# A change to a kernel

A Trainium2 kernel in raw Bass. Each change is traced through the code before it is run; then its result is given, and at the end why.

## The inputs

From the reference program:

~~~python
D_MODEL = 1024
BATCH = 1
SEQ = 256
DEPTH = 1
HG_HEADS = 8
HG_KEY_DIM = 128
HG_VAL_DIM = D_MODEL // HG_HEADS
HG_KEY = HG_HEADS * HG_KEY_DIM
HG_VAL = HG_HEADS * HG_VAL_DIM
HG_CHUNK = 64
SG_GROUPS = 8
SG_GROUP_DIM = 64
SG_WIDTH = SG_GROUPS * SG_GROUP_DIM
SG_CHUNK = 128
FFN_HIDDEN = ((8 * D_MODEL // 3 + 255) // 256) * 256
PLE_DIM = 256
EPS = 1e-6
IN_SPLITS = (HG_KEY, HG_KEY, HG_KEY, HG_VAL, HG_VAL, SG_WIDTH, SG_WIDTH, D_MODEL, D_MODEL)
N_IN = HG_KEY * 3 + HG_VAL * 2 + SG_WIDTH * 2 + D_MODEL * 2
DEPTH_2 = 2
N_MIXERS = 2
FOURIER_GROUPS = 4
FOURIER_GROUP_DIM = D_MODEL // FOURIER_GROUPS
RET_HEADS = 4
RET_QK_DIM = D_MODEL // RET_HEADS
RET_V_DIM = 2 * RET_QK_DIM
RET_CHUNK = 128
ROPE_BASE = 10000.0
D_FF = -(-8 * D_MODEL // (3 * 256)) * 256
_drawn_inputs = setup_inputs
def setup_inputs(seed=0):
    out = dict(first_inputs(seed))
    for name, value in second_inputs(seed + 1).items():
        if name != "x":
            out[name + "_2"] = value
    return out
def setup_inputs(seed=0):
    import zlib
    import numpy as np
    out = dict(_drawn_inputs(seed))
    spreads = {}
    factors = {'sg_b': 2.684,
     'sg_ln_b': 5.742,
     'b_ada_2': 6.359,
     'norm_mix_g_2': 8.0,
     'norm_ffn_g_2': 8.0,
     'final_norm_g_2': 2.824,
     'b_ada_final_2': 4.281}
    for name, (base, spread) in spreads.items():
        noise = np.random.default_rng([zlib.crc32(name.encode()), seed]).standard_normal(out[name].shape)
        drawn = base * np.exp(spread * noise) if base else spread * noise
        out[name] = __import__('jax').numpy.asarray(drawn.astype(out[name].dtype))
    for name, factor in factors.items():
        out[name] = (out[name] * factor).astype(out[name].dtype)
    return out
~~~

## The kernel

This version passes the check below. Parts that the changes do not touch are left out, as marked.

~~~python
from contextlib import ExitStack
import concourse.bass as bass
from concourse import mybir
F32 = mybir.dt.float32
F32R = mybir.dt.float32r
U8 = mybir.dt.uint8
ALU = mybir.AluOpType
ACT = mybir.ActivationFunctionType
AX = mybir.AxisListType
P = 128
S = 256
TT = S // P
D = 1024
# ... lines 14 to 19 stand in the diff
RH = 4
RV = 512
EPS = 1e-6
# ... lines 23 to 25 left out
RAW = 3
WS = 4
GROUPS = FT // 2
# ... lines 29 to 40 left out
BANKS = 4
# ... lines 42 to 63 left out
ORDER = stream_order()
AT_RAW = {c: n for n, c in enumerate(ORDER)}
# ... lines 66 to 72 left out
def plan_psum():
    use, u = {}, 0
    for name, n in [("zu", 1), ("zv", 1), ("qa", 1), ("fa", 1), ("ba", 1), ("zi", 2), ("zg", 2),
                    ("qb", 1), ("fb", 1), ("bb", 1), ("ga", 2), ("gb", 2), ("wb", 2), ("wa", 2),
                    ("wout", 2), ("ffn0", GROUPS), ("down0", 2), ("pleg", 2),
                    ("fo", 2), ("ffn1", GROUPS), ("down1", 2), ("rva", 2), ("rq", 2), ("rk", 2), ("rvb", 2),
# ... lines 79 to 81 left out
    jobs, release, split, counts, splits, k = {}, [], {}, {}, 0, 0
    table = [("norm0", 4, "split"), ("rstd", 1, "rows_read"), ("sgu", 2, "sgu_read"), ("pa", 16, "p_copied"),
             ("offa", 2, "off_copied"), ("pva", 2, "pv_read"), ("tb", 2, "split"), ("pb", 16, "p_copied"),
             ("offb", 2, "off_copied"), ("pvb", 2, "pv_read"), ("ta", 4, "split"),
             ("tm", 4, "split"), ("norm1", 2, "norm"), ("ple", 4, "ple_read"), ("norm1b", 2, "norm"),
# ... lines 87 to 92 stand in the diff
             ("h2", GROUPS, "split"), ("rows3", 2, "row_copied"), ("rows4", 2, "row_copied"), ("rows5", 2, "row_copied")]
    for name, n, kind in table:
        jobs[name] = k
        for _ in range(n):
            if kind in ("norm", "split"):
                split[k] = splits
                splits += 1
            half = (k - jobs[name]) % 2
            sem = {"norm": ("norm_read", "norm_act")[half], "split": "lo_done"}.get(kind, kind)
# ... lines 102 to 108 stand in the diff
USE, JOB, RELEASE, SPLIT = plan_psum()
def tile_job(name, t, half=0):
    if name == "norm0":
        return JOB[name] + 2 * half + t
    return (JOB[name + "b"] if name in ("norm1", "norm2") and t else JOB[name] + 2 * t) + half
PIECES = 4
FINE = 2
def pieces_done(n):
    return n + 1 + (PIECES - 1) * min(n + 1, FINE)
RQ = {}
# ... lines 119 to 126 left out
def program(nc, stream, x, pT, cols, rows, sg_wT, masks, ident, dft, rot, decay, out):
    with ExitStack() as ctx:
        base = (nc.sbuf_base + 255) // 256 * 256
        def sb(name, kb, shape, dt=F32):
            return nc.alloc_sbuf_tensor_at(name, shape, dt, offset=int(base + kb * 1024))
        raw = sb("raw", 0, [P, RAW, 2048])
        w_hi = sb("w_hi", 24, [P, WS, 2048], F32R)
        w_lo = sb("w_lo", 56, [P, WS, 2048], F32R)
        ht = [sb("ht_hi", 96, [P, KT, S], F32R), sb("ht_lo", 104, [P, KT, S], F32R)]
# ... lines 136 to 142 left out
        mod = sb("mod", 173.875, [P, 112])
        moda = sb("moda", 174.375, [P, 5, 8])
# ... lines 145 to 150 left out
        hb = sb("hb", 181.25, [P, 2, 512])
# ... lines 152 to 177 left out
        prow = sb("prow", 185.25, [P, 2, D])
        praw = sb("praw", 193.25, [P, 2, S])
        pt = [sb("pt_hi", 195.25, [P, 2, S], F32R), sb("pt_lo", 197.25, [P, 2, S], F32R)]
        dg = sb("dg", 88, [P, KT, P], F32R)
# ... lines 182 to 192 stand in the diff
        vr_lo = [sb(f"vr_lo{gr}", at, [P, TT, RV], F32R) for gr, at in enumerate((152, 181.25, 164, 168))]
        ar_hi = sb("ar_hi", 144, [P, RH, 2, S], F32R)
        ar_lo = sb("ar_lo", 88, [P, RH, 2, S], F32R)
        yr = [sb("yr0", 120, [P, RH * RV]), sb("yr1", 88, [P, RH * RV])]
        gg = sb("gg", 185.25, [P, TT, RH * RV])
        dt = sb("dt", 88, [P, RH, 2, S])
        rt = sb("rt", 205.25, [P, 2, S])
        rab = sb("rab", 164, [P, 2, 4, S])
        gsig = sb("gsig", 118, [P, TT, D])
        plex = sb("plex", 199.25, [P, TT, D])
        outb = sb("outb", 185.25, [P, TT, D])
        gfin = sb("gfin", 193.25, [P, D])
        pair = [ctx.enter_context(nc.psum_tensor(f"pair{i}", [P, 2, 512], F32)) for i in range(2)]
        tp = [ctx.enter_context(nc.psum_tensor(f"tp{i}", [P, 512], F32)) for i in range(BANKS)]
        warm = tp[BANKS - 1]
        sems = {}
        def sem(name):
            if name not in sems:
                sems[name] = ctx.enter_context(nc.semaphore(name))
            return sems[name]
        landed = [sem(f"landed{i}") for i in range(RAW)]
# ... lines 214 to 220 left out
        raw_done = sem("raw_done")
        hi_done = sem("hi_done")
# ... lines 223 to 225 left out
        tp_done = sem("tp_done")
        t_hi = sem("t_hi")
        lo_done = sem("lo_done")
        norm_read = sem("norm_read")
# ... lines 230 to 274 left out
        x_half = sem("x_half")
        cs_hi = sem("cs_hi")
# ... lines 277 to 283 stand in the diff
        v_hi = sem("v_hi")
        ar_his = sem("ar_his")
        ar_done = sem("ar_done")
        def colv(name, i, n=1):
# ... lines 288 to 295 stand in the diff
            if value > 0:
                eng.wait_ge(s, value)
        def wait_evac(eng, use):
            eng.wait_ge(evac[use % 2], use // 2 + 1)
        def wait_landed(eng, n):
            eng.wait_ge(landed[n % RAW], 16 * (n // RAW + (n % RAW > 1)))
        block = ctx.enter_context(nc.Block())
        @block.sync
        def _(sp):
            def piece(n, q, sem):
                part = slice(q * 512, (q + 1) * 512)
                sp.dma_start(raw[:, n, part], stream[n][:, part]).then_inc(sem[q], 16)
# ... lines 308 to 313 left out
            sp.dma_start(raw[:, 2, :], stream[2]).then_inc(landed[2], 16)
            for n in range(RAW, NRAW):
                sp.wait_ge(raw_done, pieces_done(n - RAW))
                sp.dma_start(raw[:, n % RAW, :], stream[n]).then_inc(landed[n % RAW], 16)
# ... lines 318 to 322 left out
        def _(pool):
# ... lines 324 to 332 left out
            pool.wait_ge(hi_done, pieces_done(2))
# ... lines 334 to 336 left out
            pool.wait_ge(hi_done, pieces_done(5))
            pool.dma_start(crow[:], rows[4:5, :].to_broadcast([P, D])).then_inc(crow_in, 16)
            pool.dma_start(hgrow[:].rearrange("p a b -> p (a b)"), rows[1:2, :].to_broadcast([P, D])).then_inc(hg_in, 16)
# ... lines 340 to 343 left out
            pool.wait_ge(tp_done, JOB["ta"] + 4)
            pool.dma_start(prow[:].rearrange("p a b -> p (a b)"),
                           rows[2:4, :].rearrange("(o a) b -> o (a b)", o=1).to_broadcast([P, 2 * D])).then_inc(prow_in, 16)
            for t in range(TT):
                pool.wait_ge(tp_done, JOB["tm"] + 2 * t + 2)
                pool.dma_start(xres[:, t, :], x[:, t, :]).then_inc(x_again[t], 16)
            pool.wait_ge(merged, 2)
            pool.dma_start(praw[:], pT).then_inc(p_in, 16)
            rsqrt(RQ["mix"], 4)
            rsqrt(RQ["ffn"], 2)
            pool.wait_ge(w_used, W0["down0"] + GROUPS)
            pool.dma_start(csr[:], dft).then_inc(dft_in, 16)
            rsqrt(RQ["norm2"], 2)
            rsqrt(RQ["norm3"], 2)
            pool.wait_ge(tp_done, JOB["rows1"] + 2)
            pool.dma_start(dt[:], decay).then_inc(decay_in, 16)
            pool.dma_start(rt[:], rot).then_inc(rot_in, 16)
# ... lines 361 to 365 left out
        def _(pe):
            def passes(a, b):
                return [(a[1], b[0]), (a[0], b[0]), (a[0], b[1])]
            wsp = (w_hi, w_lo)
            def wait_chunk(w):
                pe.wait_ge(raw_done, pieces_done(AT_RAW["w", w]))
# ... lines 372 to 374 left out
            def claim(k):
                if k >= BANKS:
                    name, value = RELEASE[k - BANKS]
                    pe.wait_ge(sem(name), value)
            def wide_first(w, use, c):
                pe.wait_ge(hi_done, pieces_done(w))
# ... lines 381 to 402 left out
            def feat(w, use, c):
                pe.wait_ge(hi_done, pieces_done(w))
# ... lines 405 to 473 left out
            def outer_by_halves(w, use, src, before, after, middle):
                def part(c, t, half):
# ... lines 476 to 499 left out
            def outer_by_pieces(w, n, use, src, before, after):
                def part(c, t, a0, b0, dst, first=0):
# ... lines 502 to 562 left out
            def wait_split(name, n):
                pe.wait_ge(lo_done, SPLIT[JOB[name]] + n)
# ... lines 565 to 581 left out
            def down(name, jobs, after, last=False):
                before = {(0, 0): lambda: wait_split(jobs, GROUPS - 3),
# ... lines 584 to 737 left out
            for name in ("qa", "fa", "ba"):
                for c in range(2):
# ... lines 740 to 744 left out
                    if name == "ba" and c == 0:
                        pe.wait_ge(ln_done, 2)
                        pe.wait_ge(sgu_in, 48)
                        for j in range(2):
# ... lines 749 to 754 left out
                            mm.then_inc(tp_done, 1)
# ... lines 756 to 773 left out
            outer(W0["wa"], 4, USE["wa"], tiles(gt),
                  before={(0, 0): lambda: wait_split("ta", 1), (2, 0): lambda: wait_split("ta", 2),
# ... lines 776 to 778 left out
            outer(W0["wout"], 4, USE["wout"], tiles(ht),
                  before={(0, 0): lambda: wait_split("tm", 2), (0, 1): lambda: wait_split("tm", 4)},
# ... lines 781 to 785 left out
            outer_by_halves(W0["pleg"], USE["pleg"], tiles(ht),
                            before=(lambda: wait_split("tx", 2), lambda: wait_split("tx", 4)),
                            after=turn_tile("tx", xres, 1, x_ready, 4), middle=turn_halves("norm2", xn, 0, 1, 3))
            pe.wait_ge(cs_done, 1)
            def features(name, t, normed):
                for gr in range(4):
# ... lines 792 to 794 left out
                    claim(k)
                    for d in range(2):
                        for n, (a, b) in enumerate(passes(ht, cs)):
                            mm = pe.matmul(tp[k % BANKS][:, 0:2 * HALF].rearrange("p (a b) -> p a b", a=2),
                                           a[:, 2 * gr + d, t * P:(t + 1) * P],
# ... lines 800 to 829 stand in the diff
                                       (GROUPS - 3, 1): turn_tile("norm4", xn, 0, xn_done, 7)})
            turned_head(W0["rva"], USE["rva"], turn_tile("norm4", xn, 1, xn_done, 8), "norm4")
# ... lines 832 to 834 left out
            for c in range(4):
# ... lines 836 to 838 left out
                if c:
                    for hd in ((), (0,), (1, 2), (3,))[c]:
# ... lines 841 to 846 left out
                        mm.then_inc(tp_done, 1)
# ... lines 848 to 852 left out
            for c in range(8):
# ... lines 854 to 858 left out
                if c < RH:
                    for t in range(TT):
# ... lines 861 to 867 left out
                        mm.then_inc(tp_done, 1)
                elif c > RH:
                    turn_head(c - RH - 1)
            outer(W0["ro"], 8, USE["ro"], tiles(gt),
                  before={(0, 0): lambda: wait_split("ty", 2), (2, 0): lambda: wait_split("ty", 4),
# ... lines 873 to 878 left out
        def _(act):
# ... lines 880 to 882 left out
            def split_hi(w):
# ... lines 884 to 889 left out
                sc.activation(w_hi[:, w % WS, :], raw[:, n % RAW, :], ACT.Copy).then_inc(hi_done, 1)
            def tick(w):
                split_hi(w + WS)
            def pair_ready(w):
                at_least(act, w_used, w + 1)
            def evacuate(dst, use, func, scale=1.0, last=True):
                ins = sc.activation(dst, pair[use % 2][:], func, scale=scale)
                if last:
                    ins.then_inc(evac[use % 2], 1)
            def hi(k, dst, src=None):
                if src is None:
                    at_least(act, tp_done, k + 1)
                    src = tp[k % BANKS][:]
                sc.activation(dst, src, ACT.Copy).then_inc(t_hi, 1)
# ... lines 904 to 906 left out
            def norm_scaled(name, t, scale, shift, dst, half=1):
                k = tile_job(name, t, half)
                act.wait_ge(tp_done, k + 1)
                if k in SPLIT:
                    at_least(act, lo_done, SPLIT[k] - 1)
                for m in range(4):
                    f = 4 * half + m
                    ins = sc.activation(dst[:, m * P:(m + 1) * P], tp[k % BANKS][:, m * P:(m + 1) * P], ACT.Identity,
                                        scale=scale[:, f:f + 1], bias=0.0 if shift is None else shift[:, f:f + 1])
                ins.then_inc(sem(RELEASE[k][0]), 1)
            def norm_hi(name, t, half):
                k = tile_job(name, t, half)
                act.wait_ge(sem(RELEASE[k][0]), RELEASE[k][1])
# ... lines 920 to 1001 left out
            def scaled_hi(t, half):
                k = tile_job("norm0", t, half)
                act.wait_ge(tp_done, k + 1)
                for m in range(4):
                    f = 4 * half + m
                    ins = sc.activation(hx[0][:, f, t * P:(t + 1) * P], tp[k % BANKS][:, m * P:(m + 1) * P], ACT.Identity,
# ... lines 1008 to 1011 left out
            def scaled_gelu(dst, use):
                act.wait_ge(rstd_done, RQ["norm0"] + 2)
                for t in range(TT):
                    ins = sc.activation(dst[:, t, :], pair[use % 2][:, t, :], ACT.Gelu, scale=st[:, RQ["norm0"] + t, 2, 0:1])
# ... lines 1016 to 1043 left out
            def head_gates(half):
# ... lines 1045 to 1070 left out
                sc.activation(kb[:], pair[USE[b] % 2][:].rearrange(as4, b=2), ACT.Sigmoid, scale=-1.0).then_inc(evac[USE[b] % 2], 1)
# ... lines 1072 to 1113 left out
            def embedded(n):
                k = JOB["ple"] + n
                act.wait_ge(tp_done, k + 1)
                sc.activation(plex[:, n // 2, n % 2 * 512:(n % 2 + 1) * 512], tp[k % BANKS][:],
                              ACT.Copy).then_inc(sem("ple_read"), 1)
# ... lines 1119 to 1122 left out
            sc.activation(pt[0][:], praw[:], ACT.Copy).then_inc(pt_hi, 1)
# ... lines 1124 to 1145 left out
            turned_tile("tx", ht, 0)
# ... lines 1147 to 1149 left out
            turned_tile("tx", ht, 1)
            act.wait_ge(dft_in, 16)
            act.wait_ge(x_ready, 4)
            sc.activation(cs[0][:], csr[:], ACT.Copy).then_inc(cs_hi, 1)
            w = W0["pleg"] + 3
            def dft_his(name, t, groups):
# ... lines 1156 to 1162 stand in the diff
            act.wait_ge(half_ready, 5)
            sc.activation(gsig[:, 0, :].rearrange("p (a b) -> p a b", a=2), pair[USE["pleg"] % 2][:],
                          ACT.Sigmoid).then_inc(evac[USE["pleg"] % 2], 1)
            norm_squares(RQ["norm2"], 0, 5)
            norm_his("norm2", 0, moda[:, 0, :], mod[:, 0:8], early=True)
# ... lines 1168 to 1171 left out
            dft_his("dft1", 0, (0,))
            act.wait_ge(x_half, 1)
            sc.activation(xn[:, 1, 0:512], xres[:, 1, 0:512], ACT.Square,
                          accum_out=st[:, RQ["norm2"] + 1, 0, 1:2]).then_inc(x_half, 1)
            dft_his("dft1", 0, (1,))
            act.wait_ge(x_ready, 6)
            sc.activation(xn[:, 1, 512:D], xres[:, 1, 512:D], ACT.Square,
                          accum_out=st[:, RQ["norm2"] + 1, 0, 0:1]).then_inc(ss_done, 1)
            dft_his("dft1", 0, (2, 3))
# ... lines 1181 to 1197 stand in the diff
            for w in range(W0["down1"], W0["down1"] + GROUPS - 4):
                if w == W0["down1"] + 4:
# ... lines 1200 to 1203 left out
            boundary(W0["down1"] + GROUPS - 1, RQ["norm4"], "norm4", 9, moda[:, 2, :], mod[:, 48:56])
            def values(name, gr):
# ... lines 1206 to 1208 left out
                sc.activation(vr_hi[:, :, gr * RV:(gr + 1) * RV], pair[(USE[name] + c) % 2][:], ACT.Copy).then_inc(v_hi, 1)
# ... lines 1210 to 1214 left out
            def score_his(heads):
                for hd in heads:
                    act.wait_ge(sem("sc_read"), hd + 1)
                    sc.activation(ar_hi[:, hd, :, :], dt[:, hd, :, :], ACT.Copy).then_inc(ar_his, 1)
# ... lines 1219 to 1257 left out
        def _(dve):
            v = nc.vector
            steps = [0]
            def link(ins):
                steps[0] += 1
                ins.then_inc(step, 1)
# ... lines 1264 to 1266 left out
            whi32 = as_f32(w_hi[:])
            ht32, gt32, tt32 = as_f32(ht[0][:]), as_f32(gt[0][:]), as_f32(tt[0][:])
            def split_lo(w):
                if w >= NW:
                    return
                n = AT_RAW["w", w]
                dve.wait_ge(hi_done, pieces_done(w))
                v.tensor_tensor(w_lo[:, w % WS, :], raw[:, n % RAW, :], whi32[:, w % WS, :],
                                ALU.subtract).then_inc(raw_done, 1)
            def ada(a):
                n = AT_RAW["a", a]
                wait_landed(dve, n)
                for half in range(2):
                    src = raw[:, n % RAW, half * D:(half + 1) * D]
# ... lines 1281 to 1286 stand in the diff
                    ada(ADA_STATIC[w])
            def ready(use, t, w, halves):
# ... lines 1289 to 1292 left out
            def mean(q):
                dve.wait_ge(ss_done, SS[q])
                v.tensor_scalar(st[:, q, 1, 0:1], st[:, q, 0, 0:1], 1.0 / D, EPS, ALU.mult, ALU.add).then_inc(ms_done, 1)
# ... lines 1296 to 1298 left out
            def two(a):
# ... lines 1300 to 1305 left out
            def scaled(name, t, scale, shift, dst, half=0):
                k = tile_job(name, t, half)
                dve.wait_ge(tp_done, k + 1)
                if k in SPLIT:
                    at_least(dve, lo_done, SPLIT[k] - 1)
                for m in range(4):
                    f = 4 * half + m
                    ins = v.tensor_scalar(dst[:, m * P:(m + 1) * P], tp[k % BANKS][:, m * P:(m + 1) * P],
                                          scale[:, f:f + 1], None if shift is None else shift[:, f:f + 1],
                                          ALU.mult, *(() if shift is None else (ALU.add,)))
                ins.then_inc(sem(RELEASE[k][0]), 1)
            def norm_lo(name, t, half):
                k = tile_job(name, t, half)
                dve.wait_ge(t_hi, SPLIT[k] + 1)
                where = (slice(None), slice(4 * half, 4 * half + 4), slice(t * P, (t + 1) * P))
                v.tensor_tensor(ht[1][where], hb[:, k % 2, :].rearrange("p (k s) -> p k s", k=4), ht32[where],
                                ALU.subtract).then_inc(lo_done, 1)
            def norm_jobs(name, t, scale, shift=None, between=None):
                k = tile_job(name, t)
                scaled(name, t, scale, shift, hb[:, k % 2, :])
                dve.wait_ge(norm_read, RELEASE[k][1])
                norm_lo(name, t, 0)
                if between is not None:
                    tick(between)
                norm_lo(name, t, 1)
            def lo(k, dst, hi32, src):
                at_least(dve, t_hi, SPLIT[k] + 1)
                v.tensor_tensor(dst, src, hi32, ALU.subtract).then_inc(lo_done, 1)
# ... lines 1334 to 1339 left out
            def post(q, t, use, row):
# ... lines 1341 to 1345 left out
                v.tensor_tensor(xres[:, t, :], xres[:, t, :], xn[:, t, :], ALU.add).then_inc(x_ready, 1)
            def gated_post(t, use, w, halves, row, rows):
# ... lines 1348 to 1350 left out
                v.tensor_tensor(two(xn[:, t, :]), pair[p][:], two(row), ALU.mult).then_inc(evac[p], 1)
                wait_evac(dve, use + t)
                v.tensor_tensor(xres[:, t, :], xres[:, t, :], xn[:, t, :], ALU.add).then_inc(x_ready, 1)
            def mod_columns(a, b, used):
                dve.wait_ge(raw_done, pieces_done(AT_RAW["a", used - 1]))
# ... lines 1356 to 1360 left out
            def gate_diagonals(gate, read=None, dg=dg):
                if read is not None:
                    dve.wait_ge(tp_done, read)
# ... lines 1364 to 1370 left out
                for side in range(2):
                    ins = v.tensor_tensor(dg[:, :, side * h:(side + 1) * h], eyes[:].unsqueeze(1).to_broadcast([P, KT, h]),
                                          as_f32(modr[:, side, :]).unsqueeze(2).to_broadcast([P, KT, h]), ALU.mult)
                ins.then_inc(dg_done, 1)
# ... lines 1375 to 1390 left out
            def head_gates(half, read_banks):
                q, f, b = ("qa", "fa", "ba") if half == 0 else ("qb", "fb", "bb")
                def keys(d, name, kx):
                    wait_evac(dve, USE[name])
                    for hd in range(HH):
                        n = 8 * d + HH * half + hd
                        ins = v.tensor_scalar(kx[:, hd, :], kx[:, hd, :], lbt[:, 0, n:n + 1], None, ALU.mult)
                    return ins
                def gates(d, fx):
                    for hd in range(HH):
                        n = 8 * d + HH * half + hd
                        ins = v.tensor_scalar(fx[:, hd, :], fx[:, hd, :], lbt[:, 0, n:n + 1], lbt[:, 4, n:n + 1],
# ... lines 1403 to 1472 left out
            def lo_piece(w, q):
                part = slice(q * 512, (q + 1) * 512)
# ... lines 1475 to 1477 left out
            def raw_lo(t, half):
# ... lines 1479 to 1485 left out
                for m in range(4):
# ... lines 1487 to 1489 left out
                    ins = v.scalar_tensor_tensor(out=hx[1][:, f, tk], in0=bank[:, m * P:(m + 1) * P], scalar=mix_pre(f),
# ... lines 1491 to 1512 left out
            for t in range(TT):
                ins = v.tensor_scalar(rr[:, t, :], ones[:], st[:, q + t, 2, 0:1], None, ALU.mult)
# ... lines 1515 to 1594 left out
            def merge(t):
                ready(USE["wa"], t, W0["wa"] + 3, 2)
                p = (USE["wa"] + t) % 2
                v.tensor_tensor(two(ga[:, t, :]), two(ga[:, t, :]), pair[p][:], ALU.mult).then_inc(evac[p], 1)
                wait_evac(dve, USE["wa"] + t)
                v.tensor_tensor(ga[:, t, :], ga[:, t, :], gb[:, t, :], ALU.add).then_inc(merged, 1)
# ... lines 1601 to 1628 left out
            v.tensor_tensor(pt[1][:], praw[:], as_f32(pt[0][:]), ALU.subtract).then_inc(pt_done, 1)
# ... lines 1630 to 1644 left out
            for c in range(GROUPS - 4):
                tick(w + c)
                if c == 0:
# ... lines 1648 to 1650 left out
                    gate_diagonals(mod[:, 16:24])
# ... lines 1652 to 1654 left out
            turned_tile("tx", ht, ht32, 0)
# ... lines 1656 to 1658 left out
            turned_tile("tx", ht, ht32, 1)
            dve.wait_ge(cs_hi, 1)
            v.tensor_tensor(cs[1][:], csr[:], as_f32(cs[0][:]), ALU.subtract).then_inc(cs_done, 1)
            w = W0["pleg"] + 3
# ... lines 1663 to 1682 stand in the diff
                wait_evac(dve, USE["pleg"] + 1) if half else dve.wait_ge(sig_half, 1)
                link(v.tensor_tensor(xn[:, 1, part], plex[:, 1, part], gsig[:, 1, part], ALU.mult))
                if half:
                    dft_los("dft1", 0, (0,))
                v.tensor_tensor(xres[:, 1, part], xres[:, 1, part], xn[:, 1, part], ALU.add).then_inc(x_ready if half else x_half, 1)
            dft_los("dft1", 0, (1,))
            q = RQ["norm2"] + 1
            dve.wait_ge(x_half, 2)
            dve.wait_ge(ss_done, SS[q])
            link(v.tensor_tensor(st[:, q, 0, 0:1], st[:, q, 0, 0:1], st[:, q, 0, 1:2], ALU.add))
# ... lines 1693 to 1710 stand in the diff
            def boundary(w, use, halves, row, rows, q, name, scale, shift, columns=None):
                if columns is not None:
# ... lines 1713 to 1717 left out
                norm_lo(name, 0, 0)
                norm_lo(name, 0, 1)
# ... lines 1720 to 1735 left out
            def value_los(name, gr):
                use = USE[name] + gr % 2
                dve.wait_ge(v_hi, gr + 1)
                v.tensor_tensor(vr_lo[gr][:], pair[use % 2][:], vr32[:, :, gr * RV:(gr + 1) * RV],
                                ALU.subtract).then_inc(evac[use % 2], 1)
# ... lines 1741 to 1745 left out
            for n, name in enumerate(("rq", "rk")):
                dst = qr if n == 0 else kr
                for m in range(2):
# ... lines 1749 to 1759 left out
                    v.tensor_tensor(dst[:, 2 * m:2 * m + 2, 1, :], d[:, :, 0, :], c[:, :, 1, :], ALU.add).then_inc(rot_done, 1)
# ... lines 1761 to 1765 left out
            def score_los(heads):
                for hd in heads:
                    dve.wait_ge(ar_his, hd + 1)
                    v.tensor_tensor(ar_lo[:, hd, :, :], dt[:, hd, :, :], ar32[:, hd, :, :], ALU.subtract).then_inc(ar_done, 1)
            for c in range(4):
                for hd in ((), (0,), (1, 2), (3,))[c]:
                    k = JOB["sc"] + hd
                    dve.wait_ge(tp_done, k + 1)
# ... lines 1774 to 1783 left out
            def gated_head(hd):
                dve.wait_ge(sem("av_read"), 2 * hd + 2)
                wait_evac(dve, USE["rg"] + hd)
                for t in range(TT):
                    z = gg[:, t, hd * RV:(hd + 1) * RV]
                    ins = v.tensor_tensor(z, z, yr[t][:, hd * RV:(hd + 1) * RV], ALU.mult)
                ins.then_inc(y_done, 1)
# ... lines 1791 to 1794 left out
            for c in range(5):
# ... lines 1796 to 1798 left out
                if c < RH:
                    for t in range(TT):
# ... lines 1801 to 1804 left out
                        v.tensor_scalar(st[:, q, 1, 0:1], mv[:, t, 1:2], EPS, None, ALU.add).then_inc(ms_done, 1)
                    for t in range(TT):
                        k, q = JOB["av"] + 2 * c + t, RQ["av"] + 2 * c + t
                        dve.wait_ge(rstd_done, q + 1)
                        v.tensor_scalar(yr[t][:, c * RV:(c + 1) * RV], tp[k % BANKS][:], mv[:, t, 0:1], st[:, q, 2, 0:1],
                                        ALU.subtract, ALU.mult).then_inc(sem("av_read"), 1)
# ... lines 1811 to 1853 left out
            shifted(0, slice(0, D)).then_inc(out_ready, 1)
            q, use = q + 1, use + 1
            for n, (a, b) in enumerate(LAST):
# ... lines 1857 to 1860 left out
                v.tensor_tensor(xres[:, 1, a:b], xres[:, 1, a:b], xn[:, 1, a:b], ALU.add).then_inc(x_ready, 1)
# ... lines 1862 to 1866 left out
                else:
                    c = 0 if final else n + 1
                    ins = v.scalar_tensor_tensor(out=st[:, q, 1, c:c + 1], in0=st[:, q, 0, n:n + 1], scalar=1.0 / D,
                                                 in1=st[:, q, 1, n:n + 1], op0=ALU.mult, op1=ALU.add)
                    ins.then_inc(ms_done, 1) if final else link(ins)
# ... lines 1872 to 1877 left out
            for a, b in LAST:
                shifted(1, slice(a, b)).then_inc(out_ready, 1)
def kernel(**inputs):
# ... lines 1881 to 1883 left out
    def get(name):
        return np.ascontiguousarray(inputs[name])
    def deep(w, n):
        k, cols = w.shape
        kt = 2048 // n
        a = w.reshape(k // (kt * P), kt, P, cols // n, n)
        return a.transpose(3, 0, 2, 1, 4).reshape(-1, P, 2048)
    def gate_up(wg, wu):
        return deep(np.stack([wg.reshape(D, -1, 256), wu.reshape(D, -1, 256)], axis=2).reshape(D, -1), 512)
    def across(w):
# ... lines 1894 to 1900 stand in the diff
    z = {}
    off = 0
# ... lines 1903 to 1906 left out
    ri, fi, fo = get("w_ret_in_2")[0], get("w_ffn_in_2"), get("w_ffn_out_2")
    parts = {
        "zu": deep(z["zu"], 512), "zv": deep(z["zv"], 512),
        "zi": deep(z["zi"], 512), "zg": deep(z["zg"], 512), "ga": deep(z["ga"], 512), "gb": deep(z["gb"], 512),
        "wa": outer(get("w_a")[0]), "wb": outer(get("w_b")[0]), "wout": outer(get("w_out")[0]),
        "ffn0": gate_up(get("w_gate")[0], get("w_up")[0]), "down0": outer(get("w_down")[0]),
# ... lines 1913 to 1918 left out
    for half, h in enumerate("ab"):
# ... lines 1920 to 1927 left out
    table = np.concatenate([columns(get(n).reshape(-1)) for n in (
        "norm_mix_pre", "norm_ffn_pre", "norm_mix_g_2", "norm_ffn_g_2", "final_norm_g_2", "c_2", "lb_gamma_fwd",
        "lb_gamma_bwd", "sg_b", "b_ada_2", "b_ada_final_2")], axis=1)
    rows = np.stack([np.concatenate([get("sg_ln_g")[0], get("sg_ln_b")[0]]), get("hg_norm")[0],
                     get("norm_mix_post")[0], get("norm_ffn_post")[0], get("c_2")[0]])
    f32 = np.float32
    n = np.arange(P)
    masks = [n[:, None] == n[None, :]]
    for lv in range(7):
        h = 1 << lv
        masks.append((n[:, None] // (2 * h) == n[None, :] // (2 * h)) & (n[:, None] // h != n[None, :] // h))
# ... lines 1939 to 1946 stand in the diff
    lg = np.log1p(-np.exp2(-5.0 - np.arange(RH)))
    d = m[None, :] - m[:, None]
    decay = np.stack([np.where(d >= 0, np.exp(np.maximum(d, 0) * lg[h]), np.exp(np.maximum(-d, 0) * lg[RH - 1 - h]))
                      for h in range(RH)]) / 16.0
    decay = decay.astype(f32).reshape(RH, 2, P, S).transpose(2, 0, 1, 3)
    arrays = {
        "stream": stream,
        "x": get("x")[0].reshape(TT, P, D).transpose(1, 0, 2),
        "pT": get("p")[0, 0].T.reshape(2, P, S).transpose(1, 0, 2),
        "cols": table, "rows": rows,
        "sg_wT": get("sg_w")[0].transpose(2, 0, 1),
# ... lines 1958 to 1968 left out
~~~

## The check

Each version is built for the chip and then run in the instruction-level simulator with its race detector on. The run must end, and the outputs must be finite and agree with the reference within bounds. A version can fail by a data race, a semaphore race, a deadlock, NaN or inf, wrong values, a read of memory that it has not written, or a refusal by the build. The simulator fills memory that was never written with NaN and refuses most reads of bytes that still belong to an earlier tile.

## Change 1, to the kernel above

~~~diff
--- before.py
+++ after.py
@@ -14,6 +14,8 @@
 KT = D // P
 FF = 2816
 HALF = 130
+FGROUPS = 4
+ROW = 288
 FT = FF // P
 HEADS = 8
 HH = HEADS // 2
@@ -87,6 +89,7 @@
              ("h0", GROUPS, "split"), ("tx", 4, "split"),
              ("norm2", 2, "norm"), ("dft1", 4, "split"),
              ("norm2b", 2, "norm"), ("rows0", 2, "row_copied"), ("dft1b", 4, "split"),
+             ("nyq", 1, "top_read"),
              ("norm3", 4, "norm"), ("h1", GROUPS, "split"), ("rows1", 2, "row_copied"),
              ("norm4", 4, "norm"), ("sc", 4, "sc_read"), ("rows2", 2, "row_copied"),
              ("av", 8, "av_read"), ("ty", 8, "split"), ("norm5", 4, "norm"),
@@ -102,7 +105,7 @@
             if kind == "split":
                 release.append((sem, splits))
             else:
-                counts[sem] = counts.get(sem, 0) + 1
+                counts[sem] = counts.get(sem, 0) + (FGROUPS if name == "nyq" else 1)
                 release.append((sem, counts[sem]))
             k += 1
     return use, jobs, release, split
@@ -182,11 +185,12 @@
         dgb = sb("dgb", 185.25, [P, KT, P], F32R)
         eyes = sb("eyes", 176.75, [P, P // 2])
         modr = sb("modr", 174.3125, [P, 2, KT], F32R)
+        mixf = [hb, sb("hc", 122, [P, 2, 512])]
         prods = [sb("prod_a", 92, [P, 2, TT, 256]), sb("prod_b", 193.25, [P, 2, TT, 256])]
-        csr = sb("csr", 112, [P, 2, 768])
-        cs = [sb("cs_hi", 185.25, [P, 2, 768], F32R), sb("cs_lo", 191.25, [P, 2, 768], F32R)]
+        csr = sb("csr", 112, [P, 2, 2 * S])
+        cs = [sb("cs_hi", 185.25, [P, 2, 2 * S], F32R), sb("cs_lo", 191.25, [P, 2, 2 * S], F32R)]
         grow = [sb("grow0", 201.25, [P, D]), sb("grow1", 197.25, [P, D])]
-        tt = [sb("tt_hi", 112, [P, TT, 4, 2 * HALF], F32R), sb("tt_lo", 134, [P, TT, 4, 2 * HALF], F32R)]
+        tt = [sb("tt_hi", 112, [P, TT, 4, ROW], F32R), sb("tt_lo", 134, [P, TT, 4, ROW], F32R)]
         qr = sb("qr", 112, [P, RH, 2, S])
         kr = sb("kr", 120, [P, RH, 2, S])
         vr_hi = sb("vr_hi", 128, [P, TT, RH * RV], F32R)
@@ -277,7 +281,10 @@
         cs_done = sem("cs_done")
         dg_done = sem("dg_done")
         rot_done = sem("rot_done")
-        mix_done = sem("mix_done")
+        sin_done = sem("sin_done")
+        sin_copied = sem("sin_copied")
+        cos_done = sem("cos_done")
+        mix_sum = sem("mix_sum")
         mix_hi = sem("mix_hi")
         mix_lo = sem("mix_lo")
         y_done = sem("y_done")
@@ -288,8 +295,8 @@
             return col[:, COLS[name] + i:COLS[name] + i + n]
         def mix_pre(f):
             return idn[:, P + f:P + f + 1]
-        def mixed(gr):
-            return pair[(USE["fo"] + gr // 2) % 2][:, gr % 2, :]
+        def mixed(two, part):
+            return pair[(USE["fo"] + two) % 2][:, part, :]
         def prod(j):
             return prods[j // 2 % 2][:, j % 2, :, :]
         def at_least(eng, s, value):
@@ -800,30 +807,46 @@
                                            b[:, d, 0:2 * S].rearrange("p (a b) -> p a b", a=2)[:, :, 0:HALF],
                                            start=(d == 0 and n == 0), stop=(d == 1 and n == 2))
                     mm.then_inc(tp_done, 1)
-            def tokens(name, t, groups):
-                for gr in groups:
+            def tokens(name, t, two, part):
+                for gr in (2 * two, 2 * two + 1):
                     wait_split(name, gr + 1)
-                    for m in range(2):
-                        for part in range(2):
-                            for o, (a, b) in enumerate(passes(tt, cs)):
-                                mm = pe.matmul(mixed(gr)[:, m * S:(m + 1) * S],
-                                               a[:, t, gr, part * HALF + m:part * HALF + m + P],
-                                               b[:, t, (2 - m) * part * S:((2 - m) * part + 1) * S],
-                                               start=(t == 0 and m == 0 and part == 0 and o == 0),
-                                               stop=(t == 1 and m == 1 and part == 1 and o == 2))
-                    if t:
-                        mm.then_inc(mix_done, 1)
+                    for o, (a, b) in enumerate(passes(tt, cs)):
+                        mm = pe.matmul(mixed(two, part)[:, gr % 2 * S:(gr % 2 + 1) * S],
+                                       a[:, t, gr, part * HALF:part * HALF + P], b[:, t, part * S:(part + 1) * S],
+                                       start=(t == 0 and gr % 2 == 0 and o == 0), stop=(t == 1 and gr % 2 == 1 and o == 2))
+                if t:
+                    mm.then_inc(sin_done if part else cos_done, 1)
+            def top_bins():
+                k = JOB["nyq"]
+                wait_split("dft1b", FGROUPS)
+                claim(k)
+                for t in range(TT):
+                    for o, (a, b) in enumerate(passes(tt, cs)):
+                        top = a[:, t, :, :].rearrange("p a b -> p (a b)")[:, P:P + 3 * ROW + 1:ROW // 32]
+                        mm = pe.matmul(tp[k % BANKS][0:97, 0:S], top, b[:, t, 0:S],
+                                       start=(t == 0 and o == 0), stop=(t == 1 and o == 2))
+                mm.then_inc(tp_done, 1)
             features("dft1", 0, "norm2")
             wait_evac(pe, USE["pleg"])
             wait_evac(pe, USE["pleg"] + 1)
-            tokens("dft1", 0, (0, 1))
+            tokens("dft1", 0, 0, 1)
+            tokens("dft1", 0, 0, 0)
+            tokens("dft1", 0, 1, 1)
             turn_halves("norm2", xn, 1, 2, 4)()
+            tokens("dft1", 0, 1, 0)
             gate_rows("rows0", 1)
-            tokens("dft1", 0, (2, 3))
             features("dft1b", 1, "norm2b")
-            tokens("dft1b", 1, range(4))
+            tokens("dft1b", 1, 0, 1)
+            tokens("dft1b", 1, 0, 0)
+            top_bins()
+            tokens("dft1b", 1, 1, 1)
+            tokens("dft1b", 1, 1, 0)
+            def mixed_ready(c):
+                pe.wait_ge(mix_lo, c + 1)
+                if c == 0:
+                    pe.wait_ge(mix_sum, 2)
             outer(W0["fo"], 4, USE["fo"], tiles(ht),
-                  before={(c, 0): lambda c=c: pe.wait_ge(mix_lo, max(c + 1, 2)) for c in range(4)},
+                  before={(c, 0): lambda c=c: mixed_ready(c) for c in range(4)},
                   after={(1, 1): turn_tile("norm3", xn, 0, xn_done, 5)})
             ffn("ffn1", "h1", turn_tile("norm3", xn, 1, xn_done, 6), "norm3")
             down("down1", "h1", after={(4, 1): lambda: gate_rows("rows1", 2),
@@ -1156,7 +1179,7 @@
                 for gr in groups:
                     k = JOB[name] + gr
                     act.wait_ge(tp_done, k + 1)
-                    hi(k, tt[0][:, t, gr, :], tp[k % BANKS][:, 0:2 * HALF])
+                    hi(k, tt[0][:, t, gr, 0:2 * HALF], tp[k % BANKS][:, 0:2 * HALF])
             def gate_half(t, half):
                 ins = sc.activation(gsig[:, t, half * 512:(half + 1) * 512], pair[(USE["pleg"] + t) % 2][:, half, :], ACT.Sigmoid)
                 ins.then_inc(evac[(USE["pleg"] + t) % 2] if half else sig_half, 1)
@@ -1181,17 +1204,26 @@
             tick(w - 3)
             norm_his("norm2", 1, moda[:, 0, :], mod[:, 0:8], early=True)
             gate_rows("rows0", grow[0])
-            dft_his("dft1b", 1, (0, 1, 2))
+            dft_his("dft1b", 1, range(FGROUPS))
+            def copy_sins(two):
+                act.wait_ge(sin_done, two + 1)
+                sc.activation(mixf[two][:, :, S:2 * S], mixed(two, 1).rearrange("p (a b) -> p a b", a=2), ACT.Copy).then_inc(sin_copied, 1)
+            def mix_his(gr):
+                k = JOB["nyq"]
+                act.wait_ge(mix_sum, 2 * (gr // 2) + 2)
+                act.wait_ge(tp_done, k + 1)
+                sc.activation(mixf[gr // 2][0:1, gr % 2, S:2 * S], tp[k % BANKS][32 * gr:32 * gr + 1, 0:S], ACT.Copy).then_inc(sem("top_read"), 1)
+                act.wait_ge(sem("top_read"), gr + 1)
+                sc.activation(ht[0][:, 2 * gr:2 * gr + 2, :], mixf[gr // 2][:, gr % 2, :].rearrange("p (a b) -> p a b", a=2),
+                              ACT.Copy).then_inc(mix_hi, 1)
+            copy_sins(0)
+            mix_his(0)
+            copy_sins(1)
+            mix_his(1)
             tick(w - 2)
-            dft_his("dft1b", 1, (3,))
-            def mix_his(groups):
-                for gr in groups:
-                    act.wait_ge(mix_done, gr + 1)
-                    sc.activation(ht[0][:, 2 * gr:2 * gr + 2, :], mixed(gr).rearrange("p (a b) -> p a b", a=2),
-                                  ACT.Copy).then_inc(mix_hi, 1)
-            mix_his((0, 1))
+            mix_his(2)
             tick(w - 1)
-            mix_his((2, 3))
+            mix_his(3)
             tick(w)
             boundary(W0["fo"] + 3, RQ["norm3"], "norm3", 7, moda[:, 1, :], mod[:, 24:32])
             ffn("ffn1", "h1")
@@ -1281,6 +1313,13 @@
                     ins = v.scalar_tensor_tensor(out=src, in0=src, scalar=1.0, in1=crow[:], op0=ALU.mult, op1=ALU.mult,
                                                  accum_out=mod[:, 2 * a + half:2 * a + half + 1])
                 ins.then_inc(raw_done, 1)
+            def split_lo_half(w, half):
+                n = AT_RAW["w", w]
+                part = slice(half * D, (half + 1) * D)
+                dve.wait_ge(hi_done, pieces_done(w))
+                ins = v.tensor_tensor(w_lo[:, w % WS, part], raw[:, n % RAW, part], whi32[:, w % WS, part], ALU.subtract)
+                if half:
+                    ins.then_inc(raw_done, 1)
             def tick(w):
                 split_lo(w + WS)
                 if w in ADA_STATIC:
@@ -1663,20 +1702,20 @@
             def dft_los(name, t, groups):
                 for gr in groups:
                     k = JOB[name] + gr
-                    lo(k, tt[1][:, t, gr, :], tt32[:, t, gr, :], tp[k % BANKS][:, 0:2 * HALF])
+                    lo(k, tt[1][:, t, gr, 0:2 * HALF], tt32[:, t, gr, 0:2 * HALF], tp[k % BANKS][:, 0:2 * HALF])
             def normed_halves(t):
                 dve.wait_ge(rstd_done, RQ["norm2"] + t + 1)
                 for half in range(2):
                     part = slice(half * 512, (half + 1) * 512)
                     v.tensor_scalar(xn[:, t, part], xres[:, t, part], st[:, RQ["norm2"] + t, 2, 0:1], None,
                                     ALU.mult).then_inc(xn_done if half else row_half, 1)
-                norm_jobs("norm2", t, moda[:, 0, :], mod[:, 0:8])
             wait_evac(dve, USE["pleg"])
             dve.wait_ge(sem("ple_read"), 2)
             link(v.tensor_tensor(xn[:, 0, :], plex[:, 0, :], gsig[:, 0, :], ALU.mult))
             v.tensor_tensor(xres[:, 0, :], xres[:, 0, :], xn[:, 0, :], ALU.add).then_inc(x_ready, 1)
             mean(RQ["norm2"])
             normed_halves(0)
+            norm_jobs("norm2", 0, moda[:, 0, :], mod[:, 0:8])
             dve.wait_ge(sem("ple_read"), 4)
             for half in range(2):
                 part = slice(half * 512, (half + 1) * 512)
@@ -1693,18 +1732,32 @@
             v.tensor_scalar(st[:, q, 1, 0:1], st[:, q, 0, 0:1], 1.0 / D, EPS, ALU.mult, ALU.add).then_inc(ms_done, 1)
             dft_los("dft1", 0, (2, 3))
             normed_halves(1)
-            dft_los("dft1b", 1, (0,))
-            tick(w - 3)
-            dft_los("dft1b", 1, (1, 2, 3))
+            k = tile_job("norm2", 1)
+            scaled("norm2", 1, moda[:, 0, :], mod[:, 0:8], hb[:, k % 2, :])
+            split_lo_half(w - 3 + WS, 0)
+            dve.wait_ge(norm_read, RELEASE[k][1])
+            norm_lo("norm2", 1, 0)
+            norm_lo("norm2", 1, 1)
+            split_lo_half(w - 3 + WS, 1)
+            dft_los("dft1b", 1, range(FGROUPS))
+            def mix_sums(two):
+                dve.wait_ge(sin_copied, two + 1)
+                dve.wait_ge(cos_done, two + 1)
+                cos, sin = mixed(two, 0).rearrange("p (a b) -> p a b", a=2), mixf[two][:, :, S:2 * S]
+                v.tensor_tensor(mixf[two][:, :, 0:S], cos, sin, ALU.subtract).then_inc(mix_sum, 1)
+                v.tensor_tensor(sin, cos, sin, ALU.add).then_inc(mix_sum, 1)
+            def mix_los(gr):
+                dve.wait_ge(mix_hi, gr + 1)
+                v.tensor_tensor(ht[1][:, 2 * gr:2 * gr + 2, :], mixf[gr // 2][:, gr % 2, :].rearrange("p (a b) -> p a b", a=2),
+                                ht32[:, 2 * gr:2 * gr + 2, :], ALU.subtract).then_inc(mix_lo, 1)
+            mix_sums(0)
+            mix_los(0)
+            mix_sums(1)
+            mix_los(1)
             tick(w - 2)
-            def mix_los(groups):
-                for gr in groups:
-                    dve.wait_ge(mix_hi, gr + 1)
-                    v.tensor_tensor(ht[1][:, 2 * gr:2 * gr + 2, :], mixed(gr).rearrange("p (a b) -> p a b", a=2),
-                                    ht32[:, 2 * gr:2 * gr + 2, :], ALU.subtract).then_inc(mix_lo, 1)
-            mix_los((0, 1))
+            mix_los(2)
             tick(w - 1)
-            mix_los((2, 3))
+            mix_los(3)
             tick(w)
             mod_columns(24, 40, 20)
             mod_scale(1, 32, colv("ffn_g", 0, 8))
@@ -1894,7 +1947,7 @@
         return w.T.reshape(-1, 2, P, D).transpose(0, 2, 1, 3).reshape(-1, P, 2 * D)
     def mirrored(w):
         a = w.reshape(-1, 2, P, D)
-        return np.stack([a[:, 0], a[:, 1, ::-1]], axis=1).reshape(D, D)
+        return np.stack([a[:, 0], np.concatenate([a[:, 1, :1], a[:, 1, :0:-1]], axis=1)], axis=1).reshape(D, D)
     def outer(w):
         return w.reshape(-1, 2, P, D).transpose(0, 2, 1, 3).reshape(-1, P, 2048)
     w_in = get("w_in")[0]
@@ -1939,8 +1992,8 @@
     masks = np.stack(masks, axis=1).astype(np.float32)
     m = np.arange(S)
     ang = 2.0 * np.pi * ((m[:, None] * m[None, :]) % S) / S
-    dft = np.concatenate([np.cos(ang), np.sin(ang), -np.sin(ang)], axis=1) / 16.0
-    dft = dft.astype(f32).reshape(2, P, 768).transpose(1, 0, 2)
+    dft = np.concatenate([np.cos(ang), np.sin(ang)], axis=1) / 16.0
+    dft = dft.astype(f32).reshape(2, P, 2 * S).transpose(1, 0, 2)
     freq = (f32(10000.0) ** (-np.arange(P, dtype=f32) / f32(P))).astype(f32)
     rang = (freq[:, None] * m[None, :].astype(f32)).astype(f32).astype(np.float64)
     rot = np.stack([np.cos(rang), np.sin(rang)], axis=1).astype(f32)
~~~

### Trace

1. Hunks in order.
- Constants: `FGROUPS = 4`, `ROW = 288`.
- PSUM plan: one job `nyq` after `dft1b`; its count on `top_read` grows by 4.
- Buffers: `hc` at 122, `csr` and `cs` narrowed to 512 columns, `tt` rows widened from 260 to 288.
- Semaphores: `sin_done`, `sin_copied`, `cos_done` and `mix_sum` replace `mix_done`; `mixed(two, part)` now picks a bank.
- PE: `tokens` split by part, new `top_bins`, new order, new `mixed_ready`.
- ACT: `dft_his` slice, `copy_sins`, new `mix_his`, ticks moved.
- DVE: `split_lo_half`, `norm_jobs` opened up at t=1, `mix_sums`, new `mix_los`, `tick(w - 3)` removed.
- Host: `mirrored` and `dft`.

2. Addresses. `tt_hi` is 2*4*288*4 = 9216 bytes, 112 to 121 KiB; t=0 ends at 116.5. `tt_lo` is 134 to 143, below `ar_hi` at 144. `csr` is 112 to 116. `hc` is 122 to 126, which is `gsig[:, 1, :]` exactly. `tt_hi` t=1 covers 116.5 to 121 and meets `gsig[:, 0, :]` at 118. Could it overwrite a live gate? ACT waits `x_ready` 6 before `dft1b`; DVE has then read both halves of `gsig`. The same wait precedes the `hc` write. `csr` against `tt_hi` t=0: PE waits `cs_done` before `features`, and ACT waits `tp_done`. Buffers in omitted lines between 126 and 144 are not printed.

3. Arithmetic. `tt` columns 0..129 hold cosine bins and 130..259 sine bins. `tokens` takes bins 0..127 at offset `part * HALF`. Bin p is CC-SS; bin 256-p is CC+SS. For p=0 the second half must hold bin 128, whose sine is zero, so it is the cosine column at index 128 alone. `mirrored` gives row 128, then `a[:, 1, :0:-1]`, rows 255..129: p=0 is 128, p=1 is 255, p=127 is 129. The two layouts agree, and every bin appears once.

4. Does `top_bins` select column 128 of each group? The flattened slice is 128 to 992 in steps of 9: 97 columns. Column 32*gr is 128+288*gr, which is correct for gr 0 to 3. The output is `[0:97, 0:256]`, one bank of `tp`. ACT reads partition 32*gr, a quadrant start, and writes partition 0.

5. The other columns touch padding: n=15 gives index 263, outside 0..259. Is that unwritten memory? For t=0 in `tt_hi` the last index is 992, byte 3968, inside old `csr` bytes, which the DMA wrote. For t=1, group 0 padding lies near 117.52 to 117.63 KiB, now beyond `csr`; later padding lies in `gsig` bytes. Who earlier wrote 117.5, and the padding bytes of `tt_lo`, stands in omitted lines. A stationary column feeds only its own output partition, so garbage at n=15 never reaches partitions 0, 32, 64, 96. The values that matter are clean; the read itself rests on earlier use of that space by earlier phases.

6. PSUM groups. `mixed(two, part)` is one bank with two groups of 256 columns. `start` occurs only for t=0, gr even, o=0. The odd group begins without it and finds clear bits, so it overwrites, as the Trainium skill's PSUM page describes for one `first_mm` per bank. At t=1 both add. Other banks are untouched by that clear. `top_bins` starts once over 97 rows, four quadrants, then adds five times.

7. Counts. At t=1: `sin_done` 1, `cos_done` 1, `nyq` `tp_done`, `sin_done` 2, `cos_done` 2. `copy_sins(0)` waits 1 and reads bank part 1 while PE writes part 0: separate banks. `mix_sums(0)` waits `sin_copied` 1 and `cos_done` 1. Its second operation reads `sin` as well and writes it in place. `mix_sum` reaches 2, then 4. `mix_his(0)` waits 2, patches row 0, waits `top_read` 1, reads. `mix_his(3)` waits `mix_sum` 4 and `top_read` 4. Each DVE operation has one PSUM input, `cos`.

8. Same-engine reads. ACT reads its own row 0 patch after `top_read`, which is a real wait. DVE `mix_los` reads what DVE wrote in `mix_sums`, behind `mix_hi`, which ACT raised after `mix_sum`. The Vector page warns that the pipeline flush does not protect such reads; the semaphore chain here does.

9. `hb` as `mixf[0]`: could ACT overwrite it while `norm_lo("norm2", 1, ...)` reads? PE raises `sin_done` only after `wait_split("dft1b", 1)`, and that `lo_done` follows `norm_lo` on DVE. Afterwards `norm3` reaches `hb` only after `fo`, which waits `mix_lo` up to 4. The added job flips `k % 2`, but all printed users derive it from `k`.

10. `fo` writes the pairs again. (0,0) writes the first pair: `mixed_ready(0)` requires `mix_sum` 2, after both readers. (0,1) writes the second pair, whose readers end at `mix_sum` 4. Is that wait missing? The body of `outer` is omitted. The old code held only groups 0 and 1 at (0,0) and had groups 2 and 3 in the second pair, waited at (2,0) and (3,0); together with `(1, 1)` as the place where tile 0 is turned, this fits all c at t=0 first. Then (3,0) waits `mix_lo` 4, which follows `mix_sum` 4, before (0,1).

11. Bank claims. `nyq` claims the release of `dft1b` group 0; `wait_split("dft1b", 4)` is stronger. The last `norm3` job claims `top_read` 4, given by `mix_his(3)` ahead of `boundary`. No cycle: `mix_his(0)` needs `nyq`, which needs only `dft_los`, and DVE issues those before `mix_sums(0)`.

12. Moved splits. `split_lo_half(w - 3 + WS, 0)` waits `hi_done`, which ACT's `tick(w - 3)` gives ahead of `norm_his`; one `raw_done` follows on half 1. The old `tick` also ran `ada` if w-3 was in `ADA_STATIC`; that table is omitted, so no loss of `ada` is shown. Later ticks follow `mix_los(1)`, before `fo` chunk 1 is needed; PE does not have to use that chunk for groups 0 to 3 to finish mixing.

13. PE turns `norm2` t=1 after tokens (0,1,1), which need `dft_los` 2 and 3. DVE issues these before `normed_halves(1)`, and ACT's `dft_his` needs `x_ready` 6, already given, and the `tp_done` of `features`, which PE issues before `tokens`. That order drains.

14. Forecast: printed counts, layout and algebra close. The riskiest new access is the padded stationary read in `top_bins`; its bad columns stay in unread PSUM rows, while initialisation of a few bytes rests on omitted lines. The overwrite by `fo` is closed by the (3,0) wait on `mix_lo`, given the inferred loop order. A pass is expected, with an uninitialised read as the leading alternative.

Verdict before the run: it passes the check (chance of passing: 75 in 100).

### Result

The version read memory that it had not written, or went out of bounds.

~~~text
RuntimeError: Attempt to read data for sbuf tensor tt_lo_115 (id: 72) accessed memory that's potentially conflicting with
  - gt_lo_55 (line 134, 
~~~

## Trying a fix

The message, cut after `gt_lo_55 (line 134, `, names a read through `tt_lo_115` of bytes that still belong to `gt_lo_55`. `dft_los` writes only `0:2 * HALF`, 260 of `ROW` = 288 columns. The slice `P:P + 3 * ROW + 1:ROW // 32` in `top_bins` steps by 9: n = 15, 16, 17 reach columns 263, 272, 281 of group 0, and the same columns recur in groups 1 and 2. Step 5 left this padding open. Keeping its results unread does not remove the stationary read. `tt_hi` has the same gap from `dft_his`. A repair that keeps this slice must write every column that it reads, in both tiles. `HALF` = 144 makes `2 * HALF` equal `ROW`, so `features` and both splits fill each row under the existing waits.

~~~diff
--- before.py
+++ after.py
@@ -14,5 +14,5 @@
 KT = D // P
 FF = 2816
-HALF = 130
+HALF = 144
 FGROUPS = 4
 ROW = 288
~~~

Each split now writes all 288 columns, and `wait_split("dft1b", FGROUPS)` precedes the read. The transform output takes 288 of 512 bank columns, and 144 bins fit each 256-column half of `cs`. Cosine bin 128 stays at column 128; sine bins move with `part * HALF`. The allocations are unchanged, but the written bytes now reach their ends. A left-out use of `HALF`, a live neighbour in those bytes, or a later fault hidden by this one remains the risk; a pass is likely. Chance of passing: 85 in 100.

The patched version passed the check.

The run confirms that with `HALF` = 144 each element that `top_bins` reads has been written under its own tile's name; the patched version was not run on a chip. The patch cures the fault and adds no wait. It gives up the narrower transform: 28 more columns per group are computed and split, and no output uses them. That no left-out line depends on the old `HALF` was a guess, and the run bears it out.

## Why change 1 failed

The rule is in the check's own text: most reads of bytes that still belong to an earlier tile are refused; here the read was refused although its result is not used. Before the change a row of `tt` was `2 * HALF` wide, exactly what `hi` and `lo` wrote, and the stationary slices in `tokens` stayed inside one group's row. There was no padding, and no slice ran across row ends.

On a chip this read alone should be harmless (not run): by `lhsT.T @ rhs`, column n feeds only output row n, and ACT reads only rows 0, 32, 64 and 96.

The trace in hindsight. Step 5 met the fault and let it go. It wrote "The values that matter are clean; the read itself rests on earlier use of that space by earlier phases." That judges the arithmetic of the output, whereas the stated check refuses the read itself. It also credited "old `csr` bytes, which the DMA wrote", although bytes written under another name are what the check refuses. Earlier use of the space is the offence, not a defence.

The printed code sufficed to find it: `hi` and `lo` stop at `2 * HALF`, no printed line writes the columns beyond, and the slice step `ROW // 32` is 9. Step 5 gave only n = 15; nine of the 97 columns fall in padding for each `t` and each side.

Step 14 called it "a few bytes" resting on omitted lines and still forecast a pass, with the uninitialised read only as the leading alternative. The loop order in step 10 stays an inference.

To carry over. When a change widens a buffer's rows or the slice that reads it, list every index the slice touches and find the write to it under that buffer's name, even where the result of those indices is never used.
